# A change to a kernel

A Trainium2 kernel in Tile. Each change is traced through the code before it is run; then its result is given, and at the end why.

## The inputs

From the reference program:

~~~python
D_MODEL = 1024
BATCH = 1
SEQ = 256
DEPTH = 2
BLOCK = 128
NORM_EPS = 1e-6
SWA_WINDOW = 128
SWA_HEADS = 4
SWA_KV_HEADS = 2
SWA_HEAD_DIM = 64
CONV_WIDTH = 256
CONV_K = 3
MLA_HEADS = 4
MLA_Q_RANK = 256
MLA_KV_RANK = 128
MLA_NOPE_DIM = 64
MLA_ROPE_DIM = 32
MLA_V_DIM = 64
ROPE_THETA = 10000.0
SB_HEADS = 4
SB_HEAD_DIM = 64
GROUP_WIDTH = 256
N_GROUPS = 4
D_MIX = GROUP_WIDTH * N_GROUPS
A_Q = SWA_HEADS * SWA_HEAD_DIM
A_KV = SWA_KV_HEADS * SWA_HEAD_DIM
SB_W = SB_HEADS * SB_HEAD_DIM
IN_SIZES = (A_Q, A_KV, A_KV,
            CONV_WIDTH, CONV_WIDTH, CONV_WIDTH,
            MLA_Q_RANK, MLA_KV_RANK, MLA_ROPE_DIM,
            SB_W, SB_W, SB_W,
            D_MIX)
D_IN = int(sum(IN_SIZES))
SPLIT_IDX = [int(v) for v in np.cumsum(IN_SIZES)[:-1]]
N_META = 16
DN_HEADS = 4
DN_DK = 128
DN_DV = 128
DN_KEY = DN_HEADS * DN_DK
DN_VAL = DN_HEADS * DN_DV
CONV_W = 4
CHUNK = 64
SA_HEADS = 8
SA_DH = 64
SA_W = SA_HEADS * SA_DH
IDX_HEADS = 8
IDX_DH = 64
K_MAX = 256
def setup_inputs(seed=0):
    out = dict(first_inputs(seed))
    for name, value in second_inputs(seed + 1).items():
        if name != "x":
            out[name + "_2"] = value
    return out
def setup_inputs(seed=0):
    import zlib
    import numpy as np
    out = dict(_drawn_inputs(seed))
    spreads = {}
    factors = {'attn_sinks': 2.828,
     'conv_b': 4.582,
     'mla_q_norm': 2.947,
     'dn_norm_g_2': 8.0,
     'b_grp_2': 8.0,
     'b_rtr_2': 7.144}
    for name, (base, spread) in spreads.items():
        noise = np.random.default_rng([zlib.crc32(name.encode()), seed]).standard_normal(out[name].shape)
        drawn = base * np.exp(spread * noise) if base else spread * noise
        out[name] = __import__('jax').numpy.asarray(drawn.astype(out[name].dtype))
    for name, factor in factors.items():
        out[name] = (out[name] * factor).astype(out[name].dtype)
    return out
~~~

## The kernel

This version passes the check below. Parts that the changes do not touch are left out, as marked.

~~~python
import numpy as np
import concourse.bass as bass
import concourse.tile as tile
from concourse import mybir
F = mybir.dt.float32
FR = mybir.dt.float32r
BF = mybir.dt.bfloat16
I32 = mybir.dt.int32
AF = mybir.ActivationFunctionType
OP = mybir.AluOpType
AX = mybir.AxisListType
PSUM = bass.MemoryType.PSUM
NEG = -1.0e30
D = 1024
TM1 = 256
CAP = 64
MAIN = 64
EPS = 1e-6
WARM0 = 20
ASIDE = ({0: (0,), 1: (), 2: ()}, {1: (), 2: ()})
EARLY = (0, 0), (0, 1)
RING2 = 12, 13
FIRSTW = 3
PIECE = 512
WARM3 = 16, 16
WARM2 = 24, 10, 10
WARM1 = 8
GORD = (1, 3, 2, 0)
SEQ = (1, "conv", 3, 2, 0)
PAIRS = [*range(0, 16), *range(32, 48), *range(16, 32), *range(48, 64)]
SWAP = [(i + 16) % 32 for i in range(32)]
def _consts():
# ... lines 33 to 43 left out
    same = (j // 64) == (i // 64)
# ... lines 45 to 61 left out
    c["i32"] = np.broadcast_to(np.arange(32), (128, 32))
    c["slot"] = np.where(np.arange(128)[:, None] % 64 >= MAIN, -7, 0) + (2 * np.arange(16)[None, :] + np.arange(128)[:, None] // 64) * 512 + np.arange(128)[:, None] % 64
    freq = 10000.0 ** (-np.arange(16, dtype=np.float32) / np.float32(16))
    c["freq"] = np.broadcast_to(freq.astype(np.float32), (128, 16))
    return {k: np.ascontiguousarray(np.asarray(v, np.float32)) for k, v in c.items()}
_C = _consts()
MASKS = ["lt", "causal_neg", "window_neg", "dn_a", "dn_l", "lev1", "lev2", "lev4", "lev8", "lev16", "lev32", "lev1t", "ident"]
FIRST = ["freq", "eps6", "one", "ident"]
# ... lines 70 to 73 left out
NFIRST = sum(_COFF[_k][1] for _k in FIRST)
CONST = np.concatenate([_C[_k] for _k in _COFF], 1)
CMASK = np.concatenate([_C[_k] for _k in MASKS], 1)
# ... lines 77 to 89 left out
TT = ((0, 16), (16, 144), (144, 272))
ALPHA = float((2.0 * 2) ** 0.25)
def _cols(w, idx):
    return w[:, idx].reshape(8, 128, len(idx)).transpose(1, 0, 2).reshape(128, -1)
# ... lines 94 to 148 left out
    order = ["iq", "dk", "dq", "dv", "dz", "sk", "sq", "sv"]
# ... lines 150 to 168 left out
    w13 = np.concatenate([f("w1"), f("w3")], 3)
# ... lines 170 to 172 left out
class K:
    def __init__(self, tc, ins, outs):
        self.tc, self.nc, self.ins, self.outs = tc, tc.nc, ins, outs
        self.flip = 0
        self.ring = 4
    def c(self, name):
        o, n = _COFF[name]
        return self.cst[:, o:o + n]
    def b(self, name):
        o = MASKS.index(name) * 128
        return self.mask[:, o:o + 128]
    def ps(self, tag="ps"):
        return self.pp.tile([128, 512], F, name=tag, tag=tag, bufs=4)
    def sb(self, pool):
        def make(shape, name, dt=F, tag=None, bufs=1):
            n = int(np.prod(shape[1:])) * (2 if dt == BF else 4) * bufs
            self.rec[tag or name] = max(n, self.rec.get(tag or name, 0))
            return pool.tile(shape, dt, name=name, tag=tag or name, bufs=bufs)
        self.rec = {}
        return make
    def evac(self, out, in_, eng=None):
        nc = self.nc
        if eng is None:
            self.flip ^= 1
            eng = "a" if self.flip else "v"
        if eng == "a":
            nc.scalar.copy(out, in_)
        else:
            nc.vector.tensor_copy(out, in_)
    def setup(self, ctx):
        nc, tc = self.nc, self.tc
        self.cp = ctx.enter_context(tc.tile_pool(name="const", bufs=1))
        self.wp = ctx.enter_context(tc.tile_pool(name="wring", bufs=1))
        self.rp = ctx.enter_context(tc.tile_pool(name="resid", bufs=1))
        x = [self.rp.tile([128, 1024], F, name=f"x{t}", tag=f"h{t + 1}") for t in range(2)]
        self.pp = ctx.enter_context(tc.tile_pool(name="psum", bufs=4, space=PSUM))
        self.cst = self.cp.tile([128, CONST.shape[1]], F, name="cst")
        self.pos_i = self.cp.tile([128, 2], I32, name="pos_i")
        self.vec1 = [self.cp.tile([128, V1N], F, name=f"vec1_{l}") for l in range(2)]
        self.vec2 = [self.cp.tile([128, V2N], F, name=f"vec2_{l}") for l in range(2)]
# ... lines 213 to 218 left out
        self.h0 = self.rp.tile([128, 1024], F, name="h0", tag="h0")
        self.junk = self.cp.tile([128, 512], BF, name="junk")
        self.ident = self.c("ident")
        self.mask = self.cp.tile([128, CMASK.shape[1]], BF, name="mask")
        self.identb, self.causb, self.windb = self.b("ident"), self.b("causal_neg"), self.b("window_neg")
        self.onesb = self.cp.tile([128, 128], BF, name="onesb")
        nc.vector.memset(self.onesb, 1.0)
        self.zerob = self.cp.tile([128, 128], BF, name="zerob")
        nc.vector.memset(self.zerob, 0.0)
        self.mhalf = self.cp.tile([128, 8], F, name="mhalf")
        nc.vector.memset(self.mhalf, -0.5)
        return x
    def warm(self, n):
        p = self.ps().rearrange("p (i c) -> p i c", i=4)
        for i in range(n):
            m = self.nc.tensor.matmul(p, self.zerob, self.zerob[:, None, :].to_broadcast([128, 4, 128]), start=True, stop=True)
            self.tc.keep_in_program_order(m)
    def late(self, raw):
        nc = self.nc
        nc.sync.dma_start(self.cst[:, NFIRST:], self.ins["cst"][:, NFIRST:])
        nc.sync.dma_start(self.vec1[1], self.ins["vec1"][1])
        nc.sync.dma_start(self.h0[:16], self.ins["meta"])
        for l in range(2):
            nc.sync.dma_start(self.vec2[l], self.ins["vec2"][l])
        nc.sync.dma_start(raw, self.ins["cmask"])
        nc.vector.tensor_copy(self.mask, raw)
    def wtile(self, src, cols, k=8):
        w = self.wp.tile([128, 2048], F, name="w", tag="w", bufs=self.ring)
        self.nc.sync.dma_start(w[:, :k * cols], src)
        return w[:, :k * cols].rearrange("p (k c) -> p k c", k=k)
    def wsplit(self, sb, src, cols, k=8, tags=None, aside=0):
        nc = self.nc
        n = k * cols
        w = self.wp.tile([128, 2048], F, name="w", tag="w", bufs=self.ring)
# ... lines 253 to 268 left out
    def act_set(self, name):
        return self.tc.keep_in_program_order(self.nc.scalar.preload_act_table_set(name)).ins
    def rsqrt(self, out, in_, scale, eps, mul=1.0):
        nc = self.nc
        nc.scalar.activation(out, in_, AF.Ln, bias=self.c(eps)[:in_.shape[0]], scale=scale)
        nc.scalar.activation(out, out, AF.Exp, scale=-0.5)
    def rope_tables1(self, tmp):
        nc = self.nc
        self.cs1 = self.cp.tile([128, 2, 2, 16], F, name="cs1")
# ... lines 278 to 300 left out
    def block1(self, x):
        with self.tc.tile_pool(name="act1", bufs=1, reuse_waits="tile") as ap:
# ... lines 303 to 320 left out
    def sums1(self, sb, x, t):
        ss = sb([128, 2], "ss", bufs=2)
        for hf in range(2):
            self.nc.scalar.activation(sb([128, 512], "junkx", BF, tag="bc"), x[t][:, hf * 512:(hf + 1) * 512], AF.Square,
                                      accum_out=ss[:, hf:hf + 1])
        return ss
    def rs1(self, sb, ss, n=128, eps=EPS):
        nc = self.nc
        b = sb([128, 1], "rsb", bufs=3)[:n]
        nc.vector.tensor_scalar(b, ss[:n, 0:1], 1.0 / D, eps, op0=OP.mult, op1=OP.add)
        rs = sb([128, 1], "rs", bufs=3)[:n]
        nc.scalar.activation(rs, ss[:n, 1:2], AF.Ln, bias=b, scale=1.0 / D)
        self.rooted = nc.scalar.activation(rs, rs, AF.Exp, scale=-0.5)
        return rs
    def scale1(self, sb, x, t, first=False):
# ... lines 336 to 363 left out
    def layer1(self, l, x, sb):
# ... lines 365 to 368 left out
        V = lambda k, i=0: vec[:, V1OFF[k] + i:V1OFF[k] + i + 1]
        hh, hl = self.hx
        units = ["av", 4, 0, 1, 2, 3, 5]
# ... lines 372 to 390 left out
        def fm(u, half, p=None):
            w = unit(u)
            p = self.ps("mm")[:, :256] if p is None else p
            c = slice(half * 128, half * 128 + 128)
            for j, (a, b) in enumerate(((w[0], hh), (w[0], hl), (w[1], hh))):
                for k in range(8):
                    nc.tensor.matmul(p, a[:, k, c], b[:, k], start=j == 0 and k == 0, stop=j == 2 and k == 7)
            return p
        def tm(u, t, n):
            w = unit(u)
            p = self.ps("mm")[:, :n]
            s = slice(t * 128, (t + 1) * 128)
            for j, (a, b) in enumerate(((hh, w[0]), (hl, w[0]), (hh, w[1]))):
                for k in range(8):
                    nc.tensor.matmul(p, a[:, k, s], b[:, k], start=j == 0 and k == 0, stop=j == 2 and k == 7)
            return p
# ... lines 407 to 450 left out
        def gate(g):
            p = self.ps("mm")
            for i in range(2):
                fm(9 + g, i, p[:, i * 256:(i + 1) * 256])
                if i:
                    self.silu(sg[:, 2 * g:2 * g + 2].rearrange("p i q -> p (i q)"), p, sb([128, 512], "ge"))
                yield
            here.add(("g", g))
# ... lines 459 to 475 left out
        yh, yl = sb([128, 8, 256], "yh", FR), sb([128, 8, 256], "yl", FR)
# ... lines 477 to 491 left out
        def wait(*names):
            while not all(n in here for n in names):
                yield
# ... lines 495 to 515 left out
        def softmax(t, ps, scale, sinks):
            P = (k4("P1") if t else k2("P0")).rearrange("p (h k) -> p h k", h=4)
# ... lines 518 to 566 left out
        def attend():
# ... lines 568 to 603 left out
            for i in range(2):
                H = slice(i, 4, 2)
# ... lines 606 to 642 left out
            for hp in range(2):
                H = slice(2 * hp, 2 * hp + 2)
# ... lines 645 to 672 left out
            def c_terms(h):
                r = slice(64 * (h % 2), 64 * (h % 2) + 64)
                return [(qn[r, h // 2], kn[r, h // 2]), (qr[r, h // 2], kr[r])]
# ... lines 676 to 695 left out
            def a_terms(h):
                r = slice(64 * (h // 2), 64 * (h // 2) + 64)
                return [(aq[r, h % 2], ak[r])]
# ... lines 699 to 706 left out
        def norms():
            for g in GORD:
                yield from wait(g, ("g", g))
                finish(g)
                yield
# ... lines 712 to 718 left out
        gm = self.wp.tile([128, 2048], F, name="gm", tag="w", bufs=self.ring) if l else None
        gpost = gm[:, :1024] if l else sb([128, 1024], "gpost")
        src = self.ins["npost"]
        nc.sync.dma_start(gpost, bass.AP(tensor=src.tensor, offset=src.offset + l * 1024, ap=[[0, 128], [1, 1024]]))
        mx = [k4("mxo0"), gm[:, 1024:] if l else k4("mxo1")]
        acc = {}
        def out(t, us, groups):
            for g in groups:
                for u in us:
# ... lines 728 to 733 left out
                    for j, (a, b) in enumerate(((yh, w[0]), (yl, w[0]), (yh, w[1]))):
                        for k in (2 * g, 2 * g + 1):
                            nc.tensor.matmul(o, a[:, k, s], b[:, k], start=u % 2 == 0 and (g, j, k) == (GORD[0], 0, 2 * g),
                                             stop=u % 2 == 1 and (g, j, k) == (GORD[-1], 2, 2 * g + 1))
        def sums(t, hf, ss):
            p = acc[t, hf]
            nc.scalar.activation(self.junk, p, AF.Square, accum_out=ss[:, hf:hf + 1])
            nc.vector.tensor_mul(mx[t][:, hf * 512:(hf + 1) * 512], p, gpost[:, hf * 512:(hf + 1) * 512])
        def add(t, ss):
            rs = self.rs1(small, ss)
            for hf in range(2):
                c = slice(hf * 512, (hf + 1) * 512)
                nc.vector.scalar_tensor_tensor(x[t][:, c], mx[t][:, c], rs, x[t][:, c], op0=OP.mult, op1=OP.add)
# ... lines 747 to 765 left out
        def post():
            sums(1, 0, ssq[1])
            add(1, ssq[1])
        return post
    def silu(self, out, p, e):
        nc = self.nc
        nc.scalar.activation(e, p, AF.Exp, scale=-1.0)
        nc.scalar.activation(e, e, AF.Ln, bias=self.c("one")[:e.shape[0]])
        nc.scalar.activation(e, e, AF.Exp, scale=-1.0)
        nc.vector.tensor_mul(out, e, p)
    def rpow(self, out, in_, scale, eps):
        nc = self.nc
        n = in_.shape[0]
        nc.gpsimd.tensor_scalar(out, in_, scale, eps, op0=OP.mult, op1=OP.add)
        nc.gpsimd.tensor_tensor(out, out, self.mhalf[:n, :in_.shape[1]], op=OP.pow)
    def rows(self, dst, l, name):
        src = self.ins["rows2"]
        off = src.offset + (l * 4 + ROWS2.index(name)) * 1024
        self.nc.scalar.dma_start(dst, bass.AP(tensor=src.tensor, offset=off, ap=[[0, 128], [512, 2], [1, 512]]))
        return [dst[:, 0], dst[:, 1]]
    def turned(self, h, tiles):
        res = {}
        for t in tiles:
            n = TT[t][1] - TT[t][0]
            for q in range(2):
                p = res[t, q] = self.ps()
                for c in range(4):
                    self.nc.tensor.transpose(p[:, c * 128:c * 128 + n], h[t][:n, (4 * q + c) * 128:(4 * q + c + 1) * 128],
                                             self.ident[:n, :n])
        return res
    def transposed(self, dst, h, tiles, lo=None, eng=None, got=None):
        nc = self.nc
        for (t, q), p in (got or self.turned(h, tiles)).items():
            a, b = TT[t]
            v = p.rearrange("p (c n) -> p c n", c=4)[:, :, :b - a]
            o = dst[:, 4 * q:4 * q + 4, a:b]
            if lo is None:
                self.evac(o, v, eng)
            else:
                nc.scalar.copy(o, v)
                nc.vector.tensor_sub(lo[:, 4 * q:4 * q + 4, a:b], v, o.bitcast(F))
    def spreads(self, u, s, n, between=None):
        nc = self.nc
        nm, q = s[:n, 2:3], s[:, 3:5]
        nc.vector.tensor_scalar(nm, s[:n, 0:1], s[:n, 1:2], -1.0 / D, op0=OP.add, op1=OP.mult)
        for hf in range(2):
            nc.scalar.activation(self.junk[:n], u[hf][:n], AF.Square, bias=nm, accum_out=q[:n, hf:hf + 1])
        if between:
            between(nm)
        return nm, self.rs1(self.small, q, n, 1e-5)
    def layernorm(self, items, g, b):
        nc = self.nc
        todo = []
        def scale(o, v, n, nm, aside):
            for hf in range(2):
                if hf not in aside:
                    nc.vector.scalar_tensor_tensor(o[hf], v[hf], nm, g[hf][:n], op0=OP.add, op1=OP.mult)
# ... lines 823 to 838 left out
    def block2(self, l, h):
        from contextlib import ExitStack
        last = l == 1
        with ExitStack() as ctx:
            ap = ctx.enter_context(self.tc.tile_pool(name=f"act2_{l}", bufs=1, reuse_waits="tile"))
            h1 = self.attn2(l, h, ap, last)
        with ExitStack() as ctx:
            ap = ctx.enter_context(self.tc.tile_pool(name=f"moe_{l}", bufs=1, reuse_waits="tile"))
            post = self.moe(l, h1, ap, last)
        post()
        return h1
    def attn2(self, l, h, ap, last):
        nc = self.nc
        sb = self.sb(ap)
        for tag, w, bufs in (("d2", 512, 16), ("d2m", 64, 10), ("s272", 275, 12), ("P", 432, 2), ("PT", 384, 2), ("sv", 1536, 1),
                             ("bias1", 136, 1), ("bias2", 136, 1), ("ki", 272, 1), ("misc", 272, 1), ("sml", 48, 1), ("ex", 36, 1),
                             ("m8", 8, 4), ("whi0", 2048, 1), ("wlo0", 2048, 1), ("hh", 2176, 1),
                             ("yh", 1088, 1), ("oh", 1088, 1), ("ol", 1088, 1), ("qi", 1088, 1), ("whi1", 2048, 1),
                             ("wlo1", 2048, 1), ("hl", 2176, 1), ("zo", 2176, 1), ("skq", 2176, 1), ("qkv", 3264, 1)):
            sb([128, w], tag, bufs=bufs)
        vec = self.vec2[l]
        V = lambda k, i=0, n=1: vec[:, V2OFF[k] + i:V2OFF[k] + i + n]
        self.lg = self.cp.tile([128, 3, 36], F, name="lg", tag="lg", bufs=1)
# ... lines 862 to 868 left out
        units = [("misc", 0)] + [(n, g) for n in ("dk", "dq", "dv", "dz", "iq", "sk", "sq", "sv") for g in range(2)]
# ... lines 870 to 885 left out
        def proj(p, name, i):
            w = unit(name, i // 2)
            c = slice((i % 2) * 128, (i % 2) * 128 + (80 if name == "misc" else 128))
            for j, (a, x) in enumerate(((w[0], hh), (w[0], hl), (w[1], hh))):
                for k in range(8):
                    nc.tensor.matmul(p, a[:, k, c], x[:, k], start=j == 0 and k == 0, stop=j == 2 and k == 7)
        def fm(name, i):
            p = self.ps("mm")[:, :272]
            proj(p, name, i)
            return p
# ... lines 896 to 932 left out
        def decays():
            p = self.ps()
            for i, m in enumerate(("tri_in", "blk", "top", "bot")):
                w = self.c(m) if i < 2 else self.c(m).to_broadcast([128, 128])
                if i < 2:
                    nc.tensor.matmul(p[:16, 4 * i:4 * i + 4], w[:16, :16], gg[:16, 0], start=True, stop=True)
                nc.tensor.matmul(p[:, 8 + 8 * i:16 + 8 * i], w, gg[:, 1:3].rearrange("p t h -> p (t h)"), start=True, stop=True)
            nc.vector.tensor_copy(gc[:16, 0].rearrange("p a h -> p (a h)"), p[:16, 0:8])
            nc.vector.tensor_copy(gc[:, 1:3], p[:, 8:24].rearrange("p (a t h) -> p t a h", a=2, t=2))
            nc.scalar.activation(egl, p[:, 24:40].rearrange("p (c t h) -> p t c h", c=2, t=2), AF.Exp)
# ... lines 943 to 947 left out
        def squares(i):
            c = (4, 5, 6, 7, 0, 1, 2, 3)[i]
            sq = s272("sqk")
            nc.scalar.activation(sq, qkv[:, c], AF.Square)
            for t, (a, b) in enumerate(TT):
                nc.tensor.matmul(pss[:b - a, t * 8 + c:t * 8 + c + 1], sq[:, a:b], self.c("one"), start=True, stop=True)
# ... lines 954 to 979 left out
        q0 = 16 if last else 0
        nq = 272 - q0
        def delta():
# ... lines 983 to 1003 left out
            def tile_(t):
# ... lines 1005 to 1016 left out
                E = l4("dE")
# ... lines 1018 to 1020 left out
                DA, DL = l4("DA"), l4("DL")
# ... lines 1022 to 1030 left out
                AT, LT = DA, DL
# ... lines 1032 to 1036 left out
                X, XT = l4("dX"), l4("dXT")
# ... lines 1038 to 1048 left out
                while s <= top:
# ... lines 1050 to 1052 left out
                    M = l4("dM")
                    nc.vector.tensor_mul(M[:n, :, :n], hv(pm, n)[:n], bc(f"lev{s}"))
                    yield
                    if s < top:
# ... lines 1057 to 1061 left out
                        X = X2
# ... lines 1063 to 1067 left out
                    XT = XT2
# ... lines 1069 to 1099 left out
            S = None
            for t, (a, b) in enumerate(TT):
# ... lines 1102 to 1107 left out
                for c in range(2 if t else 1):
# ... lines 1109 to 1118 left out
                    if not (t == 2 and c == 1):
# ... lines 1120 to 1129 left out
                        S = S2
# ... lines 1131 to 1148 left out
        yh = big("yh", "yh", FR)
        oh, ol = big("oh", "oh", FR), big("ol", "ol", FR)
        def select():
            rcos, rsin = self.c("rcos"), self.c("rsin")
            def rope(dst, p):
                raw = s272("raw")
                self.evac(raw, p, "a")
                t = s272("rt")
                nc.vector.stream_shuffle(t, raw, SWAP)
                nc.vector.tensor_mul(t, t, rsin)
                nc.gpsimd.tensor_mul(raw, raw, rcos)
                nc.vector.tensor_add(dst, raw, t)
# ... lines 1161 to 1230 left out
            OFF = {0: 416, 1: 0, 2: 144}
            Pm = {}
            def probs(hd):
                hp, r = hd // 2, slice(64 * (hd % 2), 64 * (hd % 2) + 64)
                P = sb([128, 432], "P", bufs=2)
# ... lines 1236 to 1256 left out
            P = probs(0)
            for hd in range(8):
# ... lines 1259 to 1268 left out
                if hd % 2:
# ... lines 1270 to 1273 left out
                    PM = s272("PM", 32)
                    self.evac(PM[:, q0:], pm[:32, q0:272])
                PT = sb([128, 384], "PT", bufs=2)
# ... lines 1277 to 1288 left out
                P = nxt
            self.yl = yl
        order = (1, 2) if last else (1, 2, 0)
        acc = {}
# ... lines 1293 to 1306 left out
        def early():
            for t in order:
                acc[0, t] = self.ps()
                yield from out(0, t, (0,))
# ... lines 1311 to 1327 left out
        yl = self.yl
# ... lines 1329 to 1333 left out
        def logits(t):
            a, b = TT[t]
            self.transposed(hT, h, [t], eng="a")
            yield
            p = self.ps()
            for k in range(8):
                nc.tensor.matmul(p[:b - a, :36], hT[:, k, a:b], wr[:, k], start=k == 0, stop=k == 7)
            nc.vector.tensor_add(self.lg[:b - a, t], p[:b - a, :36], V("brt", 0, 36)[:b - a])
            yield
        turn = {t: logits(t) for t in order}
        us = {t: sb([128, 6], "lnu_s", bufs=3) for t in order}
        for hf in range(2):
            for t in order:
                n = TT[t][1] - TT[t][0]
                if hf:
                    acc[hf, t] = self.ps("mm")
                for i, _ in enumerate(out(hf, t, (0, 1) if hf else (1,))):
                    if hf and t == order[-1] and i == 2:
                        next(turn[1])
                p = acc[hf, t]
                c = slice(hf * 512, (hf + 1) * 512)
                nc.vector.scalar_tensor_tensor(u[t][hf][:n], h[t][:n, c], ALPHA, p[:n], op0=OP.mult, op1=OP.add,
# ... lines 1356 to 1358 left out
        with self.tc.issue_after(self.rooted.ins), self.tc.issue_after(self.normed.ins):
            for t in order:
                for _ in turn[t]:
                    pass
        self.warm(WARM3[l])
        return h
    def moe(self, l, h, ap, last):
        nc = self.nc
        sb = self.sb(ap)
        tiles = (1, 2) if last else (0, 1, 2)
        T = len(tiles)
        q0 = 16 if last else 0
        nr = RING2[l]
        seq = [0]
        def wunit(src, cols, k):
            u = seq[0]
            seq[0] += 1
            u -= FIRSTW
            if u >= 0 and u % (nr + self.ring) < nr:
                w = sb([128, 2048], f"w2r{u % (nr + self.ring)}")
            else:
                w = self.wp.tile([128, 2048], F, name="w", tag="w", bufs=self.ring)
            self.tc.keep_in_program_order(nc.sync.dma_start(w, src))
            return w.rearrange("p (k c) -> p k c", k=k)
        for i in range(nr):
            sb([128, 2048], f"w2r{i}")
        lg = self.lg[:, 3 - T:]
        part = {}
        for t in tiles:
            if t:
                hi, lo = sb([128, 1024], f"hi{t}", FR), sb([128, 1024], f"lo{t}", FR)
                nc.scalar.copy(hi, h[t])
                nc.gpsimd.tensor_sub(lo, h[t], hi.bitcast(F))
                part[t] = (hi, lo)
            else:
                m = sb([48, 1024], "hi0", FR)
                nc.gpsimd.memset(m.bitcast(F), 0.0)
                nc.scalar.copy(m[:16], h[0][:16])
                nc.gpsimd.tensor_sub(m[32:48], h[0][:16], m[:16].bitcast(F))
                part[t] = (m,)
        iota = lambda n: self.c("i32")[:, None, :n].to_broadcast([128, T, n])
        S = lambda nm, n=None, dt=F: sb([128, T] + ([n] if n else []), nm, dt)
        wide = lambda x, n: x[:, :, None].to_broadcast([128, T, n])
        def first_max(x, n, m, at, hot):
            nc.vector.tensor_reduce(m, x, axis=AX.X, op=OP.max)
            c = S(f"rcand{n}", n)
            nc.vector.tensor_tensor(c, x, m[:, :, None].to_broadcast([128, T, n]), op=OP.is_equal)
            nc.vector.scalar_tensor_tensor(c, c, -64.0, iota(n), op0=OP.mult, op1=OP.add)
            nc.vector.tensor_reduce(at, c, axis=AX.X, op=OP.min)
            nc.vector.tensor_tensor(hot, c, at[:, :, None].to_broadcast([128, T, n]), op=OP.is_equal)
# ... lines 1409 to 1416 left out
        mk, at = S("rmk", 2), S("rat", 2)
# ... lines 1418 to 1438 left out
        nc.tensor.matmul(P4[:, T], ones, sel[:, T - 1], start=False, stop=False)
        if not last:
            nc.tensor.matmul(P4[:, 0], lt[:16], sel[:16, 0], start=False, stop=False)
            nc.tensor.matmul(P4[:, 1:4], ones[:16], sel[:16, 0:1].to_broadcast([16, 3, 32]), start=False, stop=False)
# ... lines 1443 to 1452 left out
        nc.vector.scalar_tensor_tensor(code, wide(ga, 2), 8.0, at, op0=OP.mult, op1=OP.add)
        nc.vector.tensor_scalar(code, code, 512.0, 64.0 * 9 * 512 - 1, op0=OP.mult, op1=OP.add)
        rk = S("rrk", 32)
        nc.vector.scalar_tensor_tensor(rk, P4[:, :T], 1.0, sel, op0=OP.add, op1=OP.mult)
        rkm = {t: rk[:, j] for j, t in enumerate(tiles)}
        if not last:
            r2 = sb([48, 32], "rrk2")
            nc.vector.tensor_copy(r2, rk[:48, 0])
            nc.vector.tensor_copy(r2[32:48], rk[:16, 0])
            rkm[0] = r2
        rows = {0: 48, 1: 128, 2: 128}
        order = [t for t in (1, 2, 0) if t in tiles]
        def onehot(g):
            OH = {}
            for t in order:
                n = rows[t]
                OH[t] = sb([n, 4, CAP], f"OH{t}", FR)
                nc.vector.tensor_tensor(OH[t], self.c("i64")[:n, None, :].to_broadcast([n, 4, CAP]),
                                        rkm[t][:n, 4 * g:4 * g + 4, None].to_broadcast([n, 4, CAP]), op=OP.is_equal)
            return OH
        OH0 = onehot(0)
        self.count(sb, P4[:, T])
        wk = sb([128, 2, T, 32], "rwork")
# ... lines 1476 to 1479 left out
        R = sb([128, 4, 272], "rowsR")
        def spread():
            for r in range(4):
                p = self.ps()
                for j, t in enumerate(tiles):
                    a, b = TT[t]
                    n = b - a
                    src = (code if r < 2 else gate)[:n, j, r % 2:r % 2 + 1]
                    nc.tensor.matmul(p[:, a:b], src.to_broadcast([n, 128]), self.ident[:n, :n], start=j == 0, stop=j == T - 1)
                self.evac(R[:, r, q0:], p[:, q0:272])
        acc = h
        pend = []
        fresh = [True]
        sums = {t: self.small([128, 6], "lns", bufs=3) for t in tiles}
        spread2 = {}
        halves = lambda x: [x[:, :512], x[:, 512:]]
        def flush(final=False):
            for t in order:
                a, b = TT[t]
                n = b - a
                for hf in range(2):
                    p = self.ps()
                    for j, (ot, ys) in enumerate(pend):
                        for m in range(2):
                            nc.tensor.matmul(p, ot[:, a:a + 128], ys[hf][m], start=j == 0 and m == 0,
                                             stop=j == len(pend) - 1 and m == 1)
                    c = slice(hf * 512, (hf + 1) * 512)
                    if fresh[0]:
                        nc.vector.scalar_tensor_tensor(acc[t][:n, c], h[t][:n, c], ALPHA, p[:n], op0=OP.mult, op1=OP.add)
                    else:
                        nc.vector.scalar_tensor_tensor(acc[t][:n, c], acc[t][:n, c], 1.0, p[:n], op0=OP.mult, op1=OP.add,
                                                       accum_out=sums[t][:n, hf:hf + 1])
                if final:
                    spread2[t] = self.spreads(halves(acc[t]), sums[t], n)
            fresh[0] = False
            pend.clear()
        def load13(i):
            return [[wunit(self.ins["w13"][l, 2 * i + s, :, q * 2048:(q + 1) * 2048], 512, 4) for q in range(2)]
                    for s in range(2)]
        def load2(i):
            return [wunit(self.ins["w2e"][l, 2 * i + s], 1024, 2) for s in range(2)]
        for g in range(8):
            OH = onehot(g) if g else OH0
            passes = [(x, OH[t]) for t in order for x in part[t]]
            xg = sb([128, 8, 4 * CAP], "xg")
            for k in range(0, 8, 2):
                p = self.ps()
                for kk in range(2):
                    for i, (x, o) in enumerate(passes):
                        nc.tensor.matmul(p[:, kk * 256:(kk + 1) * 256], x[:, (k + kk) * 128:(k + kk + 1) * 128],
                                         o.rearrange("p e c -> p (e c)"), start=i == 0, stop=i == len(passes) - 1)
                self.evac(xg[:, k:k + 2].rearrange("p k c -> p (k c)"), p)
            def first(pr, hook=None, at=4):
                i = 2 * g + pr
                w13 = load13(i)
                ph = self.ps("mm")
                for k in range(8):
                    if k == at and hook:
                        hook()
                    for s in range(2):
                        nc.tensor.matmul(ph[64 * s:64 * s + 64], xg[:, k, (2 * pr + s) * CAP:(2 * pr + s + 1) * CAP],
                                         w13[s][k // 4][:, k % 4], start=k == 0, stop=k == 7)
                ident = self.c("slot")[:, i:i + 1]
                ot = sb([128, 272], "ot", FR, bufs=2)
                o1 = sb([128, 272], "o1")
                gs = sb([128, 2], "gs", bufs=2)
                for k in range(2):
                    nc.vector.scalar_tensor_tensor(o1[:, q0:], R[:, k, q0:], ident, R[:, 2 + k, q0:], op0=OP.is_equal,
                                                   op1=OP.mult, accum_out=gs[:, k:k + 1])
                nc.vector.tensor_add(gs[:, 0:1], gs[:, 0:1], gs[:, 1:2])
                nc.vector.tensor_scalar(o1[:, q0:], R[:, 0, q0:], ident, None, op0=OP.is_equal)
                nc.vector.scalar_tensor_tensor(ot[:, q0:272], R[:, 1, q0:], ident, o1[:, q0:], op0=OP.is_equal, op1=OP.add)
                hid = sb([128, 256], "hid", bufs=2)
                nc.scalar.activation(hid, ph[:, :256], AF.Silu)
                nc.vector.scalar_tensor_tensor(hid, hid, gs[:, 0:1], ph[:, 256:], op0=OP.mult, op1=OP.mult)
                return ot, hid
            def turn(hid):
                p = self.ps()
                for f in range(2):
                    nc.tensor.transpose(p[:, f * 128:(f + 1) * 128], hid[:, f * 128:(f + 1) * 128], self.ident)
                hidT = sb([128, 2, 128], "hidT", bufs=2)
                self.evac(hidT.rearrange("p f c -> p (f c)"), p[:, :256], "a")
                return hidT
            def second(pr, ot, hidT, hook=None):
                w2 = load2(2 * g + pr)
                ys = []
                for hf in range(2):
                    if hf and hook:
                        hook()
                    p = self.ps("mm")
                    for f in range(2):
                        for s in range(2):
                            nc.tensor.matmul(p[64 * s:64 * s + 64], hidT[:, f, 64 * s:64 * s + 64],
                                             w2[s][:, f, hf * 512:(hf + 1) * 512], start=f == 0, stop=f == 1)
                    yh = sb([128, 512], "yh", FR, bufs=4)
                    yl = sb([128, 512], "yl", FR, bufs=4)
                    nc.scalar.copy(yh, p)
                    nc.vector.tensor_sub(yl, p, yh.bitcast(F))
                    ys.append((yh, yl))
                pend.append((ot, ys))
            turned = []
            o0, h0 = first(0, spread if g == 0 else None, 7)
            o1, h1 = first(1, lambda: turned.append(turn(h0)))
            second(0, o0, turned[0], lambda: turned.append(turn(h1)))
            if g == 7:
                flush()
            second(1, o1, turned[1])
            if g == 7:
                gb = self.wp.tile([128, 2, 1024], F, name="gb", tag="w", bufs=self.ring)
                src = self.ins["rows2"]
                for i in range(2):
                    off = src.offset + (l * 4 + 2 + i) * 1024
                    nc.sync.dma_start(gb[:, i], bass.AP(tensor=src.tensor, offset=off, ap=[[0, 128], [1, 1024]]))
            if g == 7:
                self.overflow(l, tiles, sb, rkm, rows, R, part, acc, q0, sums)
                nc.scalar.copy(sb([128, 1], "oid"), pend[-1][1][1][0][:, :1].bitcast(F))
                self.act_set("natural_log_exp_and_others")
            flush(g == 7)
        def post():
            self.layernorm([(acc[t], halves(acc[t]), sums[t], TT[t][1] - TT[t][0], spread2[t], ASIDE[l][t]) for t in order],
                           halves(gb[:, 0]), halves(gb[:, 1]))
        return post
    def count(self, sb, lengths):
        nc = self.nc
        mxc = sb([128, 1], "mxc")
        nc.vector.tensor_reduce(mxc, lengths, axis=AX.X, op=OP.max)
        self.rounds = (272 - MAIN + CAP - 1) // CAP
        cmp = sb([128, 5], "cmp")
        for r in range(self.rounds):
            nc.vector.tensor_scalar(cmp[:, r:r + 1], mxc, float(MAIN + CAP * r), None, op0=OP.is_gt)
        nr = sb([128, 1], "nr")
        nc.vector.tensor_reduce(nr, cmp[:, :self.rounds], axis=AX.X, op=OP.add)
        self.nri = sb([128, 1], "nri", I32)
        nc.vector.tensor_copy(self.nri, nr)
    def overflow(self, l, tiles, sb, rkm, rows, R, part, acc, q0, sums):
        nc, tc = self.nc, self.tc
        base = sb([128, 1], "obase")
        nc.vector.memset(base, float(MAIN - CAP))
        ef = sb([128, 1], "oef")
        nrv = nc.values_load(self.nri[0:1, 0:1], min_val=0, max_val=self.rounds,
                             skip_runtime_bounds_check_because="a sum of that many comparisons")
        with tc.For_i(0, nrv, 1):
            nc.vector.tensor_scalar(base, base, float(CAP), None, op0=OP.add)
            nc.vector.memset(ef, -1.0)
            with tc.For_i(0, 32, 1) as e:
                w13 = []
                for q in range(2):
                    w = self.wp.tile([128, 2048], F, name="w", tag="w", bufs=self.ring)
                    nc.sync.dma_start(w, self.ins["w13"][l, bass.ds(e, 1), :, q * 2048:(q + 1) * 2048].rearrange("o p c -> p (o c)"))
                    w13.append(w.rearrange("p (k c) -> p k c", k=4))
                nc.vector.tensor_scalar(ef, ef, 1.0, None, op0=OP.add)
                oe = sb([128, 32], "oe")
                nc.vector.tensor_scalar(oe, self.c("i32"), ef, None, op0=OP.is_equal)
                xg = sb([128, 8, CAP], "oxg", tag="xg")
                OH = {}
                for t in tiles:
                    n = rows[t]
                    re = sb([128, 1], "ore", bufs=2)
                    scr = sb([128, 32], "oscr", bufs=2)
                    nc.vector.scalar_tensor_tensor(scr[:n], rkm[t][:n], 1.0, oe[:n], op0=OP.mult, op1=OP.mult, accum_out=re[:n])
                    nc.vector.tensor_sub(re[:n], re[:n], base[:n])
                    OH[t] = sb([n, 4, CAP], f"OH{t}", FR)[:, 0]
                    nc.vector.tensor_scalar(OH[t], self.c("s64")[:n], re[:n], None, op0=OP.is_equal)
                passes = [(x, OH[t]) for t in tiles for x in part[t]]
                for k in range(8):
                    p = self.ps()
                    for i, (x, o) in enumerate(passes):
                        nc.tensor.matmul(p[:, :CAP], x[:, k * 128:(k + 1) * 128], o, start=i == 0, stop=i == len(passes) - 1)
                    self.evac(xg[:, k], p[:, :CAP])
                ident = sb([128, 1], "oid")
                nc.vector.scalar_tensor_tensor(ident, ef, 512.0, base, op0=OP.mult, op1=OP.add)
                nc.vector.tensor_add(ident, ident, self.c("col"))
                ot = sb([128, 272], "ot", FR, bufs=2)
                o1 = sb([128, 272], "o1")
                gs = sb([128, 2], "gs", bufs=2)
                for k in range(2):
                    nc.vector.scalar_tensor_tensor(o1[:64, q0:], R[:64, k, q0:], ident[:64], R[:64, 2 + k, q0:],
                                                   op0=OP.is_equal, op1=OP.mult, accum_out=gs[:64, k:k + 1])
                nc.vector.tensor_add(gs[:64, 0:1], gs[:64, 0:1], gs[:64, 1:2])
                nc.vector.tensor_scalar(o1[:64, q0:], R[:64, 0, q0:], ident[:64], None, op0=OP.is_equal)
                nc.vector.scalar_tensor_tensor(ot[:64, q0:272], R[:64, 1, q0:], ident[:64], o1[:64, q0:], op0=OP.is_equal,
                                               op1=OP.add)
                ph = self.ps("mm")
                for k in range(8):
                    nc.tensor.matmul(ph[:64], xg[:, k], w13[k // 4][:, k % 4], start=k == 0, stop=k == 7)
                hid = sb([128, 256], "hid", bufs=2)
                w = self.wp.tile([128, 2048], F, name="w", tag="w", bufs=self.ring)
                nc.sync.dma_start(w, self.ins["w2e"][l, bass.ds(e, 1)].rearrange("o p c -> p (o c)"))
                w2 = w.rearrange("p (k c) -> p k c", k=2)
                nc.scalar.activation(hid[:64], ph[:64, :256], AF.Silu)
                nc.vector.scalar_tensor_tensor(hid[:64], hid[:64], gs[:64, 0:1], ph[:64, 256:], op0=OP.mult, op1=OP.mult)
                p = self.ps()
                for f in range(2):
                    nc.tensor.transpose(p[:, f * 64:(f + 1) * 64], hid[:64, f * 128:(f + 1) * 128], self.ident[:64, :64])
                hidT = sb([128, 2, 128], "hidT", bufs=2)
                self.evac(hidT[:, :, :64], p[:, :128].rearrange("p (f c) -> p f c", f=2))
                for hf in range(2):
                    p = self.ps("mm")
                    for f in range(2):
                        nc.tensor.matmul(p[:64], hidT[:, f, :64], w2[:, f, hf * 512:(hf + 1) * 512], start=f == 0, stop=f == 1)
                    yh = sb([128, 512], "yh", FR, bufs=4)[:64]
                    yl = sb([128, 512], "yl", FR, bufs=4)[:64]
                    nc.scalar.copy(yh, p[:64])
                    nc.vector.tensor_sub(yl, p[:64], yh.bitcast(F))
                    for t in tiles:
                        a, b = TT[t]
                        n = b - a
                        c = slice(hf * 512, (hf + 1) * 512)
                        p2 = self.ps()
                        nc.tensor.matmul(p2, ot[:64, a:a + 128], yh, start=True, stop=False)
                        nc.tensor.matmul(p2, ot[:64, a:a + 128], yl, start=False, stop=True)
                        nc.vector.scalar_tensor_tensor(acc[t][:n, c], acc[t][:n, c], 1.0, p2[:n], op0=OP.mult, op1=OP.add,
                                                       accum_out=sums[t][:n, hf:hf + 1])
def program(tc, ins, out):
    from contextlib import ExitStack
    nc = tc.nc
    with ExitStack() as ctx:
        k = K(tc, ins, None)
        x = k.setup(ctx)
        x = k.block1(x)
        h = [k.h0, *x]
        for l in range(2):
            h = k.block2(l, h)
        for t in range(2):
            for c in (slice(0, 512), slice(512, 1024)):
                nc.sync.dma_start(out[t, :, c], h[t + 1][:, c])
def kernel(**inputs):
    import concourse.bacc as bacc
    from concourse.bass_utils import run_bass_kernel_spmd
    arrays = {**host1(inputs), **host2(inputs)}
    nc = bacc.Bacc("TRN2", target_bir_lowering=False, num_devices=1, dynamic_dma_scratch_size=1024)
    ins = {n: nc.dram_tensor(n, a.shape, mybir.dt.from_np(a.dtype), kind="ExternalInput").ap() for n, a in arrays.items()}
    out = nc.dram_tensor("out", (2, 128, D), F, kind="ExternalOutput").ap()
    with tile.TileContext(nc) as tc:
        program(tc, ins, out)
    r = run_bass_kernel_spmd(nc, [arrays], core_ids=[0])
    return r.results[0]["out"].reshape(1, 256, D)
~~~

## The check

Each version is built for the chip and then run in the instruction-level simulator with its race detector on. The run must end, and the outputs must be finite and agree with the reference within bounds. A version can fail by a data race, a semaphore race, a deadlock, NaN or inf, wrong values, a read of memory that it has not written, or a refusal by the build. The simulator fills memory that was never written with NaN and refuses most reads of bytes that still belong to an earlier tile. Tile gives a tile its slot at its first write; tiles of one tag take their slots in the order in which the code first writes them, while other ready work may be reordered; a deadlock over slots is found when the kernel is built. The race detector takes semaphore waits and drains, with what follows from them, as order. Queue order serves between TensorE's matmuls and transposes, except in the row-tile case below; on another engine it does not order a compute instruction's write after an earlier compute instruction's read, whatever the distance. It also counts as data races, when nothing orders them, two engines on one PSUM bank and 32-partition quadrant, reads included; two matmuls from different row tiles of one tiling mode into one bank and quadrant; and two Pool instructions in which different Q7 cores both read or both write the same 16 partitions, the cores being counted from each operand's start partition. A wait on an engine's compute instruction covers its earlier compute instructions. Most reads of SBUF or PSUM bytes last written under another tensor's name are refused, padding included.

## Change 1, to the kernel above

~~~diff
--- before.py
+++ after.py
@@ -19,8 +19,10 @@
 WARM0 = 20
 ASIDE = ({0: (0,), 1: (), 2: ()}, {1: (), 2: ()})
 EARLY = (0, 0), (0, 1)
-RING2 = 12, 13
+RING2 = 13, 14
 FIRSTW = 3
+EXTRA = 6, 7
+LATE = 12
 PIECE = 512
 WARM3 = 16, 16
 WARM2 = 24, 10, 10
@@ -1369,19 +1371,40 @@
         T = len(tiles)
         q0 = 16 if last else 0
         nr = RING2[l]
-        seq = [0]
-        def wunit(src, cols, k):
-            u = seq[0]
-            seq[0] += 1
-            u -= FIRSTW
-            if u >= 0 and u % (nr + self.ring) < nr:
-                w = sb([128, 2048], f"w2r{u % (nr + self.ring)}")
-            else:
-                w = self.wp.tile([128, 2048], F, name="w", tag="w", bufs=self.ring)
-            self.tc.keep_in_program_order(nc.sync.dma_start(w, src))
-            return w.rearrange("p (k c) -> p k c", k=k)
         for i in range(nr):
             sb([128, 2048], f"w2r{i}")
+        units = []
+        for i in range(16):
+            a = [(self.ins["w13"][l, 2 * i + s, :, q * 2048:(q + 1) * 2048], 4) for s in range(2) for q in range(2)]
+            b = [(self.ins["w2e"][l, 2 * i + s], 2) for s in range(2)]
+            units += [a] if i % 2 == 0 else [a, ahead, b] if i % 2 else []
+            ahead = b
+        units = [x for u in units for x in u]
+        got = {}
+        slot = {EXTRA[0]: "yh", EXTRA[1]: "yl"}
+        rest = [u for u in range(len(units)) if u not in slot]
+        for i, u in enumerate(rest):
+            i -= FIRSTW
+            slot[u] = f"w2r{i % (nr + self.ring)}" if i >= 0 and i % (nr + self.ring) < nr else None
+        queue = rest[:LATE] + list(EXTRA) + rest[LATE:]
+        seq = [0]
+        def wunits(n):
+            res = []
+            for u in range(seq[0], seq[0] + n):
+                while u not in got:
+                    v = queue.pop(0)
+                    src, k = units[v]
+                    if slot[v]:
+                        w = sb([128, 2048], slot[v])
+                    else:
+                        w = self.wp.tile([128, 2048], F, name="w", tag="w", bufs=self.ring)
+                    self.tc.keep_in_program_order(nc.sync.dma_start(w, src))
+                    got[v] = w.rearrange("p (k c) -> p k c", k=k)
+                res.append(got[u])
+            seq[0] += n
+            return res
+        for n in ("yh", "yl"):
+            sb([128, 2048], n)
         lg = self.lg[:, 3 - T:]
         part = {}
         for t in tiles:
@@ -1462,11 +1485,15 @@
             rkm[0] = r2
         rows = {0: 48, 1: 128, 2: 128}
         order = [t for t in (1, 2, 0) if t in tiles]
+        def ohs():
+            if last:
+                both = self.rp.tile([128, 2, 4, CAP], FR, name="OH", tag="h0")
+                return {t: both[:, t - 1] for t in tiles}
+            return {t: sb([rows[t], 4, CAP], f"OH{t}", FR) for t in order}
         def onehot(g):
-            OH = {}
+            OH = ohs()
             for t in order:
                 n = rows[t]
-                OH[t] = sb([n, 4, CAP], f"OH{t}", FR)
                 nc.vector.tensor_tensor(OH[t], self.c("i64")[:n, None, :].to_broadcast([n, 4, CAP]),
                                         rkm[t][:n, 4 * g:4 * g + 4, None].to_broadcast([n, 4, CAP]), op=OP.is_equal)
             return OH
@@ -1513,11 +1540,7 @@
                     spread2[t] = self.spreads(halves(acc[t]), sums[t], n)
             fresh[0] = False
             pend.clear()
-        def load13(i):
-            return [[wunit(self.ins["w13"][l, 2 * i + s, :, q * 2048:(q + 1) * 2048], 512, 4) for q in range(2)]
-                    for s in range(2)]
-        def load2(i):
-            return [wunit(self.ins["w2e"][l, 2 * i + s], 1024, 2) for s in range(2)]
+        ytiles = {}
         for g in range(8):
             OH = onehot(g) if g else OH0
             passes = [(x, OH[t]) for t in order for x in part[t]]
@@ -1531,7 +1554,8 @@
                 self.evac(xg[:, k:k + 2].rearrange("p k c -> p (k c)"), p)
             def first(pr, hook=None, at=4):
                 i = 2 * g + pr
-                w13 = load13(i)
+                w = wunits(4)
+                w13 = w[:2], w[2:]
                 ph = self.ps("mm")
                 for k in range(8):
                     if k == at and hook:
@@ -1561,8 +1585,10 @@
                 self.evac(hidT.rearrange("p f c -> p (f c)"), p[:, :256], "a")
                 return hidT
             def second(pr, ot, hidT, hook=None):
-                w2 = load2(2 * g + pr)
+                w2 = wunits(2)
                 ys = []
+                if pr == 0:
+                    ytiles[g] = sb([128, 4, 512], "yh", FR), sb([128, 4, 512], "yl", FR)
                 for hf in range(2):
                     if hf and hook:
                         hook()
@@ -1571,8 +1597,7 @@
                         for s in range(2):
                             nc.tensor.matmul(p[64 * s:64 * s + 64], hidT[:, f, 64 * s:64 * s + 64],
                                              w2[s][:, f, hf * 512:(hf + 1) * 512], start=f == 0, stop=f == 1)
-                    yh = sb([128, 512], "yh", FR, bufs=4)
-                    yl = sb([128, 512], "yl", FR, bufs=4)
+                    yh, yl = (y[:, 2 * pr + hf] for y in ytiles[g])
                     nc.scalar.copy(yh, p)
                     nc.vector.tensor_sub(yl, p, yh.bitcast(F))
                     ys.append((yh, yl))
@@ -1591,7 +1616,7 @@
                     off = src.offset + (l * 4 + 2 + i) * 1024
                     nc.sync.dma_start(gb[:, i], bass.AP(tensor=src.tensor, offset=off, ap=[[0, 128], [1, 1024]]))
             if g == 7:
-                self.overflow(l, tiles, sb, rkm, rows, R, part, acc, q0, sums)
+                self.overflow(l, tiles, sb, rkm, rows, R, part, acc, q0, sums, ohs)
                 nc.scalar.copy(sb([128, 1], "oid"), pend[-1][1][1][0][:, :1].bitcast(F))
                 self.act_set("natural_log_exp_and_others")
             flush(g == 7)
@@ -1611,7 +1636,7 @@
         nc.vector.tensor_reduce(nr, cmp[:, :self.rounds], axis=AX.X, op=OP.add)
         self.nri = sb([128, 1], "nri", I32)
         nc.vector.tensor_copy(self.nri, nr)
-    def overflow(self, l, tiles, sb, rkm, rows, R, part, acc, q0, sums):
+    def overflow(self, l, tiles, sb, rkm, rows, R, part, acc, q0, sums, ohs):
         nc, tc = self.nc, self.tc
         base = sb([128, 1], "obase")
         nc.vector.memset(base, float(MAIN - CAP))
@@ -1631,14 +1656,13 @@
                 oe = sb([128, 32], "oe")
                 nc.vector.tensor_scalar(oe, self.c("i32"), ef, None, op0=OP.is_equal)
                 xg = sb([128, 8, CAP], "oxg", tag="xg")
-                OH = {}
+                OH = {t: o[:, 0] for t, o in ohs().items()}
                 for t in tiles:
                     n = rows[t]
                     re = sb([128, 1], "ore", bufs=2)
                     scr = sb([128, 32], "oscr", bufs=2)
                     nc.vector.scalar_tensor_tensor(scr[:n], rkm[t][:n], 1.0, oe[:n], op0=OP.mult, op1=OP.mult, accum_out=re[:n])
                     nc.vector.tensor_sub(re[:n], re[:n], base[:n])
-                    OH[t] = sb([n, 4, CAP], f"OH{t}", FR)[:, 0]
                     nc.vector.tensor_scalar(OH[t], self.c("s64")[:n], re[:n], None, op0=OP.is_equal)
                 passes = [(x, OH[t]) for t in tiles for x in part[t]]
                 for k in range(8):
@@ -1671,14 +1695,14 @@
                 p = self.ps()
                 for f in range(2):
                     nc.tensor.transpose(p[:, f * 64:(f + 1) * 64], hid[:64, f * 128:(f + 1) * 128], self.ident[:64, :64])
+                ys = self.wp.tile([128, 2, 2, 512], FR, name="oys", tag="w", bufs=self.ring)
                 hidT = sb([128, 2, 128], "hidT", bufs=2)
                 self.evac(hidT[:, :, :64], p[:, :128].rearrange("p (f c) -> p f c", f=2))
                 for hf in range(2):
                     p = self.ps("mm")
                     for f in range(2):
                         nc.tensor.matmul(p[:64], hidT[:, f, :64], w2[:, f, hf * 512:(hf + 1) * 512], start=f == 0, stop=f == 1)
-                    yh = sb([128, 512], "yh", FR, bufs=4)[:64]
-                    yl = sb([128, 512], "yl", FR, bufs=4)[:64]
+                    yh, yl = ys[:64, 0, hf], ys[:64, 1, hf]
                     nc.scalar.copy(yh, p[:64])
                     nc.vector.tensor_sub(yl, p[:64], yh.bitcast(F))
                     for t in tiles:
~~~

### Trace

1. The hunks in order.
   - Constants: `RING2` becomes 13, 14. `EXTRA` and `LATE` are new.
   - `wunit` becomes a `units` list, `queue`, `slot` and `wunits`. Two weight units go to tags `yh` and `yl`, and both tags are declared early.
   - `ohs()`: in the last layer the one-hots live in `rp` under tag `h0`.
   - `load13` and `load2` are removed; `ytiles` is added; `first` and `second` call `wunits`.
   - `yh` and `yl` become one [128,4,512] tile each per g, one buffer.
   - `overflow` takes `ohs`, and its `yh`/`yl` move to a ring tile `oys`.

2. Unit order. The old calls per g were `load13(2g)`, `load13(2g+1)`, `load2(2g)`, `load2(2g+1)`. For even i the list gains `[a]`; for odd i it gains `[a, ahead, b]`, where `ahead` is the even i's b. That gives 4+4+2+2 = 12 units per g and 96 in all. Requests come as `wunits(4)`, `wunits(4)`, `wunits(2)`, `wunits(2)`, so `seq` advances 0, 4, 8, 10, 12. In `a`, s is outer and q inner, so `w[:2], w[2:]` makes `w13[s][q]`, as before. `k` is 4 for w13 and 2 for w2e, so `w13[s][k // 4][:, k % 4]` and `w2[s][:, f, ...]` keep their shapes. The values match.

3. Queue and slots, l = 0, taking ring 4 (an unseen line may alter `self.ring`). `rest` is 0..5, 8..95, which is 94 entries. Rest 0..2 go to the ring, and rest 3..11 (units 3,4,5,8..13) to `w2r0`..`w2r8`. `queue` is units 0..5, 8..13, 6, 7, 14 onward.
   - First trip: 0..3 are popped. The second request pops 4 and 5; then, looking for 6, it pops 8..13 and 6, then 7.
   - `wunits(2)` for 8,9 and for 10,11 finds them in `got`.
   - g=1 asks for 12..15: 12 and 13 are present, 14 and 15 are popped. From there the order is direct.

4. Can a prefetched DMA wait for a slot whose reader comes later in the code? Units 8..13 take `w2r3`..`w2r8`, used for the first time in this pool. Unit 6 takes `yh`, also first use. `w2r0` comes round at rest index 20 (unit 22, g=1); its earlier holder, unit 3, was read in `first(0)` of g=0. In l=1 the period is 18 and the same spacing holds. At the end, rest 84..87 (units 86..89) hold the ring in g=7; their readers, `first(0)` and `first(1)`, precede `gb`. Each awaited reader stands earlier in the code, so `keep_in_program_order` closes no circle.

5. Tags `yh`/`yl`. Units 6 and 7 are w13 of i=1, s=1, read by `first(1)` of g=0. `ytiles[0]` is first written by `nc.scalar.copy(yh, p)` in `second(0)`, after `first(1)` in the code, so it waits for those matmuls and they never wait for it. Size: 2048·4 = 8192 B against 4·512·4 = 8192 B.

6. With one buffer, do two g's clash? `ytiles[g]` is made at pr=0, and pr=1 uses columns 2 and 3. Indices `2 * pr + hf` run 0..3, each written on 128 partitions before `flush` reads it. `flush(g == 7)` ends each g, ahead of the next tile's first write. In g=7 the middle `flush()` reads slices 0 and 1, `second(1)` writes 2 and 3, and the final flush reads them. `nc.scalar.copy(sb([128, 1], "oid"), pend[-1][1][1][0][:, :1]...)` reads slice 3, already written. The generator unpacks exactly two values, and `g` is the current one.

7. `h0` holding one-hots. Who still needs the old `h0` in l=1? `tiles` is (1, 2), so `part`, `acc`, `sums`, `flush` and `layernorm` skip index 0, and `program` stores `h[t + 1]` only. Readers of `h[0]` lie in `attn2`, earlier in the code; Tile makes the first `onehot` write wait for them. [128,2,4,64] fp32 is 2048 B in a 4096 B slot. `both[:, t - 1]` gives 0 and 1 for tiles 1 and 2, on 128 rows each. The tile for g+1 waits for the gather matmuls of g, which stand before it. No later read of `h0` under its old name is printed.

8. One-hots in `overflow`. `o[:, 0]` of [n,4,64] is [n,64], written whole by the `is_equal` line and read whole by the matmul. For l=0, `ohs()` allots t in `order`, with 48 rows for t=0, as the loop needs. g=7's `OH` readers are all issued ahead of `overflow`.

9. `oys` in the ring, the place most like a deadlock. `gb` holds one ring slot until `post()`. Within the traced loop body come two w13 tiles, then the w2e tile, then `oys`: with `gb` that makes five tiles over four slots. Must `oys` wait for `gb`? Slots come from a free pool, and a slot is given at first write, which is `nc.scalar.copy(yh, p[:64])`. That copy follows `p`, which follows `hidT`, `hid` and `ph`; the `ph` matmuls are the last readers of both w13 tiles. So w13 slots are free by then and none of their readers depends on `oys`. Reuse inside this body already exists: `re`, with `bufs=2`, is made three times when l=0. The next trip's w13 write into that slot follows the loop's back-edge barrier.

10. `oys` operands. [128,2,2,512] FR is 8192 B, a ring slot's size. `ys[:64, 0, hf]` and `ys[:64, 1, hf]` are written on 64 partitions by Scalar and Vector, and read by matmul on the same 64. `p2` takes `ot[:64]` with K=64, matching. `yh.bitcast(F)` keeps 4-byte elements. With `yh`/`yl` out of the loop, the pending `ytiles[7]` is untouched until the last flush.

11. Engines and PSUM. No PSUM tile, matmul flag or row-tile placement changes. No explicit semaphore is written, so every wait comes from Tile. The new DMAs are plain SP loads into 128-partition tiles.

12. Space. Each layer adds one 8192 B slot, and l=1 gives back two 1024 B one-hots. The known moe tiles are about 163 KiB, the ring 32 KiB and the resid pool 12 KiB, but the const pool, the small tiles and `self.small` depend on left-out widths, so the total cannot be formed. The layout suggests care: the one-hots move only in the layer with 14 slots. This stays the unclosed risk.

13. Names. `units`, `queue`, `slot`, `got` and `rest` are closures in `moe`. The printed lines do not rebind those that `wunits` reads; a few left-out lines stand in between. `ohs` uses `last`, `rows` and `order`, all set before `OH0 = onehot(0)`.

14. Weighing. No certain fault was found. The riskiest new access is the `oys` write beside a live `gb`; the `ph` matmuls, ending the w13 tiles before `nc.scalar.copy(yh, p[:64])`, close it. The remaining doubt is a space refusal in the build. The forecast is that the version passes.

Verdict before the run: it passes the check (chance of passing: 83 in 100).

### Result

The version deadlocked.

~~~text
DeadlockException: Deadlock detected!
Tile w_8104 (needed by I-8078, BassTileLoopBlock from kernel.py::1646) is waiting for a slot of tag 'w' (without tag= or offset=, a tile's tag is its name) of pool 'wring' (bufs=4); only 1 of that tag's slots is held (by gb_8065), but this control-flow block can't start until as many are free as its body uses.
If the tiles on a line above must be live at the same time, raise bufs= for their tag or give some of them another tag.
  line 1737, in kernel: with tile.TileContext(nc) as tc:
~~~

## Trying a fix

The message says that a loop block needing a slot of tag `w`, pool `wring`, `bufs=4`, cannot start: `gb` holds one slot, and the block wants as many free at once as its body uses. The body has two w13 tiles, one w2e tile and, added by the change, `oys`: four wanted, three free. Before the change, three were wanted. `gb` is read in `post()`, after the loop, so its slot cannot be released first. Step 9 counted these five tiles but let `oys` inherit a w13 slot mid-body, which does not lower the block's demand. `oys` needs a slot outside the ring. With the ring of four, `w2r6` last holds unit 79 or 83, read in g=6, and has the same 8192 B. Moving `gb` behind the loop would delay its load.

~~~diff
--- before.py
+++ after.py
@@ -1696,5 +1696,5 @@
                 for f in range(2):
                     nc.tensor.transpose(p[:, f * 64:(f + 1) * 64], hid[:64, f * 128:(f + 1) * 128], self.ident[:64, :64])
-                ys = self.wp.tile([128, 2, 2, 512], FR, name="oys", tag="w", bufs=self.ring)
+                ys = sb([128, 2, 2, 512], "oys", FR, tag="w2r6")
                 hidT = sb([128, 2, 128], "hidT", bufs=2)
                 self.evac(hidT[:, :, :64], p[:, :128].rearrange("p (f c) -> p f c", f=2))
~~~

The body again asks for three `w` slots beside `gb`. `w2r6` has no reader after g=6 in either layer, so its one slot is free for the loop, and `oys` adds no bytes. Other loop tags keep their demand: `ot` has one pending holder of two, and in the last layer the `h0` one-hots are read before the loop. The second layer's `h0` reuse remains unproved because the deadlock may have hidden it; passing is likely. Chance of passing: 84 in 100.

The patched version passed the check.

The run confirms the cure: the build completes in both layers, so the open space total and the second layer's `h0` reuse also hold. The patched version was not run on a chip. Only the ring placement of `oys` is given up; the body's wait for the last holder of `w2r6` points back to readers in g=6, ahead of the loop, so it closes no circle. The units 79 and 83 rest on `self.ring` being 4 in both layers; the message shows `bufs=4` where the build stopped, and left-out lines could change it elsewhere. The result does not show whether `overflow`'s loop made any trip.

## Why change 1 failed

The rule that decides is Tile's, as the message gives it for this block: where a tile that lives across the loop without being used in it, as `gb` does, holds a slot of a tag, the control-flow block starts only when the free slots of that tag cover the tiles that its body makes, so that tile reduces what the body may take. Before the change the body's three ring tiles and `gb` fitted `bufs=self.ring` exactly; that fit was the only protection.

On a chip. The build stops while the instructions are being ordered, so no program exists and nothing reaches a chip.

The trace in hindsight. Step 9 went wrong at the right place and with the right count: "with `gb` that makes five tiles over four slots". It then credited a slot changing hands inside the body, as in straight-line code, although a loop block must have its slots free before it starts.

The precedent offered, `re` with `bufs=2` made three times for l=0, does not carry over. It shows that a body may make more tiles of a tag than there are buffers, but no tile outside the loop is printed as holding a slot of `ore`, while `gb` does hold one of `"w"`.

Step 4's account of the ring's last units is right for l=0 only: for l=1 they are 91 to 94, with readers also in `second(0)` and `second(1)`. That is harmless, as all precede `gb`. Step 12's doubt about space was not what stopped the build, and the patched version fits. Step 14 repeats step 9's false conclusion when it says that the `ph` matmuls close the risk of `oys` beside a live `gb`.

To carry over. When a change makes the body of a control-flow block, such as a `For_i`, share a tag with a tile that stays live across the block without being used in it, or adds a tile of such a tag on either side, add the body's tiles of that tag to those outside holders and compare the sum with `bufs`, without crediting reuse inside the body.
